# Two-layer transformer trunk with differential attention, gated delta rule and feed-forward blocks

A Trainium2 kernel in Tile, and a series of changes to it. Each change is traced through the code, then its result is given.

The kernel keeps the activations `x` in SBUF and runs attention, a feed-forward block, a gated delta network over `nb` = 4 blocks of `hb` = 4 heads, and a second feed-forward block. `dense` and `dense_tok` stream weights, split them into high and low parts on ScalarE and VectorE, and accumulate on TensorE into the two `dps` tiles. Smaller work such as `keys`, `invert`, `group` and `to_tokens` is written as generators that `tick` advances one step after each weight chunk, in the order in which they were spawned. These steps share four `mp` banks and the tagged slots of pool `gd`. Data dependencies and slot releases come from the tracked tile accesses, while `lnexp` places a table preload ahead of `Ln` and `Exp` activations in `keys` and `group`.

## The inputs

The reference program's inputs, by name, type and shape:

~~~text
x: float32 [1, 256, 2048]
mixer_norm: float32 [2, 2048]
ffn_norm: float32 [2, 2048]
diff_w_qkv: float32 [1, 2048, 6144]
diff_q_norm: float32 [1, 128]
diff_k_norm: float32 [1, 128]
diff_lambda_q1: float32 [1, 128]
diff_lambda_k1: float32 [1, 128]
diff_lambda_q2: float32 [1, 128]
diff_lambda_k2: float32 [1, 128]
diff_subln: float32 [1, 256]
diff_w_o: float32 [1, 2048, 2048]
gdn_w_in: float32 [1, 2048, 12352]
gdn_conv_w: float32 [1, 4, 8192]
gdn_A_log: float32 [1, 32]
gdn_dt_bias: float32 [1, 32]
gdn_norm: float32 [1, 128]
gdn_w_out: float32 [1, 4096, 2048]
ffn_w_up: float32 [2, 2048, 11008]
ffn_conv_w: float32 [2, 3, 11008]
ffn_conv_b: float32 [2, 11008]
ffn_w_down: float32 [2, 5504, 2048]
~~~

## The kernel

This version passes the check below.

~~~python
import math
from collections import deque
from contextlib import ExitStack
import concourse.bass as bass
import concourse.tile as tile
from concourse import mybir
F32 = mybir.dt.float32
F32R = mybir.dt.float32r
AF = mybir.ActivationFunctionType
ALU = mybir.AluOpType
AX = mybir.AxisListType
PSUM = bass.MemoryType.PSUM
DATA = mybir.DependencyInfo(mybir.DependencyClass.Sync, mybir.DependencyReason.DATA)
P = 128
T = 256
D = 2048
KD = D // P
EPS = 1e-6
CK = 4
LNEXP = "natural_log_exp_and_others"
class Trunk:
    def __init__(self, ctx, tc):
        self.tc, self.nc = tc, tc.nc
        nc = self.nc
        self.bg = deque()
        self.cp = ctx.enter_context(tc.tile_pool(name="cp", bufs=1))
        self.wp = ctx.enter_context(tc.tile_pool(name="wp", bufs=2))
        self.sp = ctx.enter_context(tc.tile_pool(name="sp", bufs=2))
        self.dps = ctx.enter_context(tc.tile_pool(name="dps", bufs=2, space=PSUM))
        self.mps = ctx.enter_context(tc.tile_pool(name="mps", bufs=4, space=PSUM))
        self.ones = self.cp.tile([P, P], F32, tag="ones", name="ones")
        nc.vector.memset(self.ones, 1.0)
        self.eps = self.cp.tile([P, 1], F32, tag="eps", name="eps")
        nc.vector.memset(self.eps, EPS)
        self.x = self.cp.tile([P, KD, T], F32, tag="x", name="x")
        self.h = [self.cp.tile([P, 2, T], F32R, tag=f"h{k}", name=f"h{k}") for k in range(KD)]
        self.onesr = self.cp.tile([P, P], F32R, tag="onesr", name="onesr")
        nc.vector.tensor_copy(self.onesr, self.ones)
        self.squares = []
        self.ss = None
        nc.scalar.preload_act_table_set(LNEXP)
    def mp(self):
        return self.mps.tile([P, 512], F32, tag="mp", name="mp")
    def spawn(self, gen):
        self.bg.append(gen)
    def tick(self):
        for g in list(self.bg):
            if next(g, self) is self:
                self.bg.remove(g)
    def weights(self, ap):
        nc = self.nc
        nk, n = ap.shape[1:]
        def tile_(tag, dt, bufs):
            t = self.wp.tile([P, CK * T], dt, tag=tag, name=tag, bufs=bufs)
            return t[:, :nk * n].rearrange("p (k n) -> p k n", n=n)
        raw, hi, lo = tile_("raw", F32, 4), tile_("whi", F32R, 3), tile_("wlo", F32R, 3)
        nc.sync.dma_start(raw, ap)
        nc.scalar.copy(hi, raw)
        nc.vector.tensor_tensor(lo, raw, hi.bitcast(F32), ALU.subtract)
        return hi, lo
    def chunks(self, kt, ck):
        return [(k, min(ck, kt - k)) for k in range(0, kt, ck)]
    def banks(self):
        return self.dps.tile([P, 2, 2 * T], F32, tag="ps", name="ps")
    def dense(self, w, kt, acts, tiles=2):
        nc = self.nc
        ps = self.banks()
        for k0, nk in self.chunks(kt, CK):
            hi, lo = self.weights(w[:, k0:k0 + nk, :])
            for k in range(nk):
                a = acts(k0 + k)
                first, last = k0 + k == 0, k0 + k == kt - 1
                for c in range(tiles):
                    s = slice(c * P, (c + 1) * P)
                    def one():
                        nc.tensor.matmul(ps[:, c, :], hi[:, k, s], a, start=first, stop=last)
                    def two():
                        nc.tensor.matmul(ps[:, c, T:], lo[:, k, s], a[:, 0, :], start=False, stop=False)
                    for f in ((one, two) if first else (two, one)):
                        f()
            self.tick()
        return ps
    def merge(self, ps, u):
        nc = self.nc
        nc.scalar.copy(u, ps[:, :, T:])
        nc.vector.tensor_tensor(u, ps[:, :, :T], u, ALU.add)
        nc.vector.tensor_tensor(u, u, self.rstd.unsqueeze(1).to_broadcast([P, 2, T]), ALU.mult)
    def dense_tok(self, w, kt, acts):
        nc = self.nc
        ps = self.banks()
        for k0, nk in self.chunks(kt, CK // 2):
            hi, lo = self.weights(w[:, k0:k0 + nk, :])
            for k in range(nk):
                a = acts(k0 + k)
                first, last = k0 + k == 0, k0 + k == kt - 1
                for c in range(2):
                    ah, al = (a[:, i, c * P:(c + 1) * P] for i in range(2))
                    nc.tensor.matmul(ps[:, c, :], ah, hi[:, k, :], start=first, stop=False)
                    nc.tensor.matmul(ps[:, c, :], ah, lo[:, k, :], start=False, stop=False)
                    nc.tensor.matmul(ps[:, c, :], al, hi[:, k, :], start=False, stop=last)
            self.tick()
        return ps
    def h_acts(self, k):
        return self.h[k]
    def norm_tile(self, k, gcol):
        nc = self.nc
        xt = self.x[:, k, :]
        hi, lo = self.h[k][:, 0, :], self.h[k][:, 1, :]
        nc.scalar.mul(hi, xt, gcol)
        nc.vector.scalar_tensor_tensor(lo, xt, gcol, hi.bitcast(F32), ALU.mult, ALU.subtract)
        self.squares.append(k)
    def add_squares(self):
        nc = self.nc
        for k in self.squares:
            if self.ss is None:
                self.ss = self.sp.tile([P, T], F32, tag="ss", name="ss", bufs=1)
                nc.scalar.square(self.ss, self.x[:, k, :])
                continue
            sq = self.sp.tile([P, T], F32, tag="sq", name="sq", bufs=2)
            nc.scalar.square(sq, self.x[:, k, :])
            nc.vector.tensor_tensor(self.ss, self.ss, sq, ALU.add)
        self.squares = []
    def norm_stat(self, wait=1):
        nc = self.nc
        r = self.sp.tile([P, T + 2], F32, tag="rstd", name="rstd", bufs=1)
        self.rstd, self.rstdc = r[:, :T], r[:, T:]
        for _ in range(wait):
            yield
        self.add_squares()
        ss, self.ss = self.ss, None
        yield
        ps = self.mp()
        nc.tensor.matmul(ps[:, :T], self.ones, ss, start=True, stop=True)
        for c in range(2):
            nc.tensor.matmul(ps[:, T + c:T + c + 1], ss[:, c * P:(c + 1) * P], self.ones[:, :1], start=True, stop=True)
        m = self.sp.tile([P, T + 2], F32, tag="sq", name="ms", bufs=2)
        nc.vector.tensor_scalar(m, ps[:, :T + 2], 1.0 / D, EPS, ALU.mult, ALU.add)
        nc.scalar.activation(r, m, AF.Ln)
        nc.scalar.activation(r, r, AF.Exp, scale=-0.5)
        nc.vector.tensor_tensor(m, m, r, ALU.mult)
        nc.vector.tensor_tensor(m, m, r, ALU.mult)
        nc.vector.tensor_scalar(m, m, -0.5, 1.5, ALU.mult, ALU.add)
        nc.vector.tensor_tensor(r, r, m, ALU.mult)
    def lnexp(self, inst):
        p = self.nc.scalar.preload_act_table_set(LNEXP)
        self.tc.add_manual_dep(p.ins, inst.ins.name, DATA)
        return self.tc.issue_after(p.ins)
    def conv(self, out, u, taps, bias):
        nc = self.nc
        n = len(taps)
        if bias is None:
            nc.scalar.mul(out, u, taps[n - 1])
        else:
            nc.scalar.activation(out, u, AF.Identity, bias=bias, scale=taps[n - 1])
        for j in range(1, n):
            nc.vector.scalar_tensor_tensor(
                out[:, j:], u[:, :T - j], taps[n - 1 - j], out[:, j:], ALU.mult, ALU.add)
    def rsqrt(self, out, ps, n):
        nc = self.nc
        nc.scalar.activation(out, ps, AF.Ln, bias=self.eps, scale=1.0 / n)
        nc.scalar.activation(out, out, AF.Exp, scale=-0.5)
    def split(self, out, a):
        self.nc.scalar.copy(out[:, 0], a)
        self.nc.vector.tensor_tensor(out[:, 1], a, out[:, 0].bitcast(F32), ALU.subtract)
    def total(self, out, parts):
        n = len(parts)
        for i, p in enumerate(parts):
            for j in range(2):
                last = self.nc.tensor.matmul(out, self.onesr, p[:, j], start=i + j == 0, stop=i + j == n)
        return last
    def add_out(self, blk, ps, done):
        x = self.x[:, 2 * blk:2 * blk + 2, :]
        for i in range(2):
            self.nc.vector.tensor_tensor(x, ps[:, :, i * T:(i + 1) * T], x, ALU.add)
        if done:
            for c in range(2):
                done(2 * blk + c)
            self.add_squares()
    def project(self, w, kt, acts, done):
        for b in range(KD // 2):
            self.add_out(b, self.dense(w[b], kt, acts), done)
    def ffn(self, w_up, w_down, nj, cols_ap, done):
        nc = self.nc
        self.spawn(self.norm_stat())
        with self.tc.tile_pool(name="fp", bufs=1) as fp:
            cols = fp.tile([P, 4, 2, nj], F32, tag="fcols", name="fcols")
            nc.scalar.dma_start(cols, cols_ap)
            acts = []
            for j in range(nj):
                ps = self.dense(w_up[j], KD, self.h_acts)
                c = []
                u = fp.tile([P, 2, T], F32, tag="u", name="u", bufs=2)
                self.merge(ps, u)
                for half in range(2):
                    o = fp.tile([P, T], F32, tag=f"cv{half}", name="cv", bufs=2)
                    c4 = [cols[:, t, half, j:j + 1] for t in range(4)]
                    self.conv(o, u[:, half, :], c4[:3], c4[3])
                    c.append(o)
                nc.scalar.activation(c[1], c[1], AF.Silu)
                a = c[0]
                nc.vector.tensor_tensor(a, c[0], c[1], ALU.mult)
                ac = fp.tile([P, 2, T], F32R, tag=f"ac{j}", name="ac")
                self.split(ac, a)
                acts.append(ac)
            self.project(w_down, nj, lambda k: acts[k], done)
    def attention(self, w_qk, w_v, w_o, nh, dist_ap, ident_ap, qg, kg, lvec, sub, done, lambda_init):
        nc, mp = self.nc, self.mp
        with self.tc.tile_pool(name="at", bufs=1) as at:
            self.spawn(self.norm_stat())
            qgs = at.tile([P, 1], F32, tag="qgs", name="qgs")
            subs = at.tile([P, 2], F32, tag="subs", name="subs")
            lp = at.tile([P, 2], F32, tag="lp", name="lp")
            nlam = at.tile([P, 1], F32, tag="nlam", name="nlam")
            dist = at.tile([P, 384], F32, tag="dist", name="dist")
            ident = at.tile([P, P], F32, tag="ident", name="ident")
            rng = [slice(0, P), slice(P, 384)]
            def prepare():
                yield
                yield
                yield
                nc.sync.dma_start(dist, dist_ap)
                nc.sync.dma_start(ident, ident_ap)
                nc.vector.tensor_scalar(qgs, qg, P ** -0.5, None, ALU.mult)
                nc.vector.tensor_scalar(subs, sub, 1.0 - lambda_init, None, ALU.mult)
                for i in range(2):
                    nc.vector.tensor_tensor(
                        lp[:, i:i + 1], lvec[:, 2 * i:2 * i + 1], lvec[:, 2 * i + 1:2 * i + 2], ALU.mult)
                yield
                pl = mp()
                nc.tensor.matmul(pl[:, :2], self.ones, lp, start=True, stop=True)
                nc.scalar.activation(lp, pl[:, :2], AF.Exp)
                nc.vector.tensor_scalar(nlam, lp[:, 1:2], lp[:, 0:1], -lambda_init, ALU.subtract, ALU.add)
            self.spawn(prepare())
            def squares(r):
                sq = at.tile([P, 2, T], F32, tag="sq", name="sq", bufs=2)
                nc.scalar.square(sq, r)
                sp = at.tile([P, 2, 2, T], F32R, tag="sqp", name="sqp", bufs=3)
                self.split(sp, sq)
                return sp
            def normed(ps, gain):
                r = at.tile([P, 2, T], F32, tag="qkr", name="qkr", bufs=3)
                self.merge(ps, r)
                sq = squares(r)
                qn = at.tile([P, 2, T], F32, tag="qkn", name="qkn", bufs=4)
                def go():
                    yield
                    pn = mp()
                    self.total(pn, [sq])
                    ri = at.tile([P, 2, T], F32, tag="ri", name="ri", bufs=2)
                    self.rsqrt(ri, pn, P)
                    nc.vector.scalar_tensor_tensor(qn, r, gain, ri, ALU.mult, ALU.mult)
                return qn, go()
            def weigh(h, qn, kn, go, aT):
                yield from go
                yield
                slope = 2.0 ** (-8.0 * (h + 1) / nh)
                l = at.tile([P, 2, 2], F32, tag="l", name="l", bufs=2)
                pr = []
                for s in range(2):
                    sc = mp()
                    nc.tensor.matmul(sc[:, rng[0]], qn[:, s, :P], kn[:, s, :P], start=True, stop=True)
                    nc.tensor.matmul(sc[:, rng[1]], qn[:, s, P:], kn[:, s, :], start=True, stop=True)
                    t = at.tile([P, 384], F32, tag="sc", name="sc", bufs=4)
                    nc.vector.scalar_tensor_tensor(t, dist, -slope, sc[:, :384], ALU.mult, ALU.add)
                    nm = at.tile([P, 2], F32, tag="nm", name="nm", bufs=4)
                    for c in range(2):
                        nc.vector.tensor_reduce(nm[:, c:c + 1], t[:, rng[c]], AX.X, ALU.max, negate=True)
                        nc.scalar.activation(t[:, rng[c]], t[:, rng[c]], AF.Exp, bias=nm[:, c:c + 1],
                                             accum_out=l[:, s, c:c + 1])
                    pr.append(t)
                nc.vector.reciprocal(l, l)
                nc.vector.tensor_scalar(l[:, 1, :], l[:, 1, :], nlam, None, ALU.mult)
                for c in range(2):
                    a, b = pr[0][:, rng[c]], pr[1][:, rng[c]]
                    nc.vector.tensor_scalar(a, a, l[:, 0, c:c + 1], None, ALU.mult)
                    nc.vector.scalar_tensor_tensor(a, b, l[:, 1, c:c + 1], a, ALU.mult, ALU.add)
                yield
                yield
                pt = mp()
                for i in range(3):
                    nc.tensor.transpose(pt[:, i * P:(i + 1) * P], pr[0][:, i * P:(i + 1) * P], ident)
                nc.vector.tensor_copy(aT, pt[:, :384])
            outs = []
            def values(h, v, aT):
                yield
                po = mp()
                for e in range(2):
                    o = po[:, e * T:(e + 1) * T]
                    es = slice(e * P, (e + 1) * P)
                    nc.tensor.matmul(o, v[:, 0, es], aT[:, :T], start=True, stop=False)
                    nc.tensor.matmul(o[:, P:], v[:, 1, es], aT[:, T:], start=False, stop=True)
                sq = squares(po.rearrange("p (e t) -> p e t", e=2))
                yield
                pn = mp()
                self.total(pn[:, :T], [sq[:, :, e, :] for e in range(2)])
                ri = at.tile([P, 2, T], F32, tag="ri", name="ori", bufs=2)
                self.rsqrt(ri[:, 0, :], pn[:, :T], 2 * P)
                for e in range(2):
                    on = at.tile([P, T], F32, tag="on", name="on", bufs=2)
                    nc.vector.scalar_tensor_tensor(
                        on, po[:, e * T:(e + 1) * T], subs[:, e:e + 1], ri[:, 0, :], ALU.mult, ALU.mult)
                    ac = at.tile([P, 2, T], F32R, tag=f"ac{h}_{e}", name="ac")
                    self.split(ac, on)
                    outs.append(ac)
            aTs = []
            for h in range(nh):
                qn, go = normed(self.dense(w_qk[h], KD, self.h_acts), qgs)
                self.spawn(go)
                kn, go = normed(self.dense(w_qk[nh + h], KD, self.h_acts), kg)
                aT = at.tile([P, 384], F32, tag=f"aT{h}", name="aT")
                self.spawn(weigh(h, qn, kn, go, aT))
                aTs.append(aT)
            for h in range(0, nh, 2):
                pv = self.dense_tok(w_v[h // 2], KD, self.h_acts)
                v = at.tile([P, 2, 2 * T], F32, tag="v", name="v", bufs=2)
                for c in range(2):
                    nc.scalar.mul(v[:, c, :], pv[:, c, :], self.rstdc[:, c:c + 1])
                for i in range(2):
                    self.spawn(values(h + i, v[:, :, i * T:(i + 1) * T], aTs[h + i]))
            self.project(w_o, 2 * nh, lambda k: self.await_(outs, k), done)
    def await_(self, items, k):
        while len(items) <= k:
            self.tick()
        return items[k]
    def gdn(self, w_gate, w_in, w_z, w_out, nb, hb, gate_ap, const_ap, hot_ap, conv_col, ng, done):
        nc, tc, mp = self.nc, self.tc, self.mp
        nq = nb * hb
        nv = 2 * nq
        gh = min(2, hb)
        gv = 2 * gh
        with tc.tile_pool(name="gd", bufs=1) as gd:
            self.spawn(self.norm_stat())
            con = gd.tile([P, 640], F32, tag="con", name="con")
            nc.sync.dma_start(con, const_ap)
            ident, mask, triu = con[:, :P], con[:, P:512], con[:, 512:640]
            hot = gd.tile([64, nv], F32, tag="hot", name="hot")
            nc.sync.dma_start(hot, hot_ap)
            gp = gd.tile([P, 2, nv], F32, tag="gp", name="gp")
            nc.sync.dma_start(gp, gate_ap)
            eps128 = gd.tile([P, 1], F32, tag="eps128", name="eps128")
            nc.vector.memset(eps128, P * EPS)
            TTs, Tas = [], []
            for i in range(2):
                TTs.append(gd.tile([P, 2 * gv, P], F32, tag=f"TT{i}", name="TT"))
                Tas.append(gd.tile([64, 2 * gv, 64], F32, tag=f"Ta{i}", name="Ta"))
                nc.gpsimd.memset(TTs[i], 0.0)
                nc.gpsimd.memset(Tas[i], 0.0)
            quad = [slice(32 * s, 32 * s + 32) for s in range(4)]
            flat = "p i c -> p (i c)"
            gates = {}
            def lin(ps):
                u = gd.tile([P, 2, T], F32, tag="u", name="u", bufs=2)
                self.merge(ps, u)
                return u
            def convs(u, tiles):
                c = gd.tile([P, 2, T], F32, tag="cv", name="cv", bufs=3)
                for i in range(2):
                    self.conv(c[:, i, :], u[:, i, :], [conv_col(t, tiles[i]) for t in range(4)], None)
                nc.scalar.activation(c, c, AF.Silu)
                return c
            def keys(hq, c, cc, b0, res):
                sq = gd.tile([P, 2, T], F32, tag="qs", name="qs", bufs=2)
                nc.scalar.square(sq, c)
                sp = gd.tile([P, 2, 2, T], F32R, tag="qp", name="qp", bufs=1)
                self.split(sp, sq)
                yield
                yield
                pn = mp()
                with self.lnexp(self.total(pn, [sp])):
                    nc.scalar.activation(sq[:, 0, :], pn[:, :T], AF.Ln, bias=eps128, scale=float(P))
                    nc.scalar.activation(sq[:, 1, :], pn[:, T:], AF.Ln, bias=self.eps, scale=1.0)
                    nc.scalar.activation(sq, sq, AF.Exp, scale=-0.5)
                nc.vector.tensor_tensor(c, c, sq, ALU.mult)
                q, k = c[:, 0, :], c[:, 1, :]
                while "rows" not in gates:
                    yield
                gb = mp()
                ds = []
                for v in range(2):
                    h = 2 * hq + v
                    sel = gd.tile([64, P], F32R, tag="sel", name="sel", bufs=2)
                    nc.gpsimd.tensor_copy(sel, hot[:, h:h + 1].to_broadcast([64, P]))
                    g = gb[:, v * T:(v + 1) * T]
                    nc.tensor.matmul(g, sel, gates["rows"], start=True, stop=True)
                    d = gd.tile([P, 384], F32, tag="d", name="d", bufs=2)
                    gc = gates["col"]
                    nc.vector.scalar_tensor_tensor(
                        d[:, :P], g[:, P:], gc[:, 1, h:h + 1], mask[:, :P], ALU.subtract, ALU.add)
                    nc.vector.scalar_tensor_tensor(
                        d[:, P:], g, gc[:, 0, h:h + 1], mask[:, P:], ALU.subtract, ALU.add)
                    nc.scalar.activation(d, d, AF.Exp)
                    ds.append(d)
                yield
                yield
                prods = []
                for r in (k, q):
                    p = mp()
                    nc.tensor.matmul(p[:, :P], k[:, P:], r[:, P:], start=True, stop=True)
                    nc.tensor.matmul(p[:, P:384], k[:, :P], r, start=True, stop=True)
                    prods.append(p)
                for v in range(2):
                    lt = gd.tile([P, 384], F32, tag="lt", name="lt", bufs=2 * hb)
                    qkt = gd.tile([P, 384], F32, tag="qkt", name="qkt", bufs=2 * hb)
                    nc.vector.tensor_tensor(lt, prods[0][:, :384], ds[v], ALU.mult)
                    nc.vector.tensor_tensor(qkt, prods[1][:, :384], ds[v], ALU.mult)
                    b = b0 + v
                    lv = lt[:, :T].rearrange("p (t c) -> p t c", t=2)
                    for r in quad:
                        nc.gpsimd.tensor_copy(
                            cc[r, :, 2 * b:2 * b + 2].rearrange("p c t -> p t c"), lv[r, :, r])
                    res.append((lt, qkt))
            def invert(cc, lqs, inv):
                while len(lqs) < 2 * hb:
                    yield
                x = gd.tile([P, 32, 32], F32, tag="s4", name="X", bufs=3)
                nc.vector.transpose(x.rearrange(flat), cc.rearrange(flat))
                t = gd.tile([P, 32, 32], F32, tag="s4", name="Ti", bufs=3)
                nc.vector.tensor_scalar(t, x, -1.0, None, ALU.mult)
                nc.vector.memset(t.rearrange(flat)[:, ::33], 1.0)
                for j in range(1, 31):
                    m = 31 - j
                    tmp = gd.tile([P, T], F32, tag="tmp", name="tmp", bufs=1)
                    w = tmp[:, :m * j].rearrange("p (i c) -> p i c", c=j)
                    nc.vector.tensor_tensor(
                        w, x[:, j + 1:, j:j + 1].to_broadcast([P, m, j]),
                        t[:, j:j + 1, :j].to_broadcast([P, m, j]), ALU.mult)
                    nc.vector.tensor_tensor(t[:, j + 1:, :j], t[:, j + 1:, :j], w, ALU.subtract)
                    if j % 3 == 0:
                        yield
                ttc = gd.tile([P, 32, 32], F32, tag="s4", name="ttc", bufs=3)
                nc.vector.transpose(ttc.rearrange(flat), t.rearrange(flat))
                tcc = gd.tile([P, 32, 32], F32, tag="s4", name="tcc", bufs=3)
                nc.vector.transpose(tcc, t.rearrange("p i c -> p c i"))
                inv += [ttc, tcc]
            def levels(TT, Ta, lts, ttc, tcc, m0):
                nm = 2 * len(lts)
                ms = slice(m0, m0 + nm)
                lview = [lt[:, :T].rearrange("p (t c) -> p t c", t=2) for lt in lts]
                def small(n):
                    return mp()[:, :nm * n].rearrange("p (m c) -> p m c", m=nm)
                for s in range(4):
                    nc.gpsimd.tensor_copy(TT[quad[s], :, quad[s]], ttc[quad[s], :, ms].rearrange("p i m -> p m i"))
                for s in range(2):
                    nc.gpsimd.tensor_copy(Ta[quad[s], :, quad[s]], tcc[quad[s], :, ms].rearrange("p c m -> p m c"))
                pp = small(32)
                for s in (0, 2):
                    for m in range(nm):
                        nc.tensor.matmul(pp[quad[s + 1], m, :], lview[m // 2][quad[s], m % 2, quad[s + 1]],
                                         tcc[quad[s], :, m0 + m], start=True, stop=True)
                pc = gd.tile([P, 2 * gv, 32], F32, tag="tmp", name="pc", bufs=1)
                nc.vector.tensor_copy(pc[quad[1]], pp[quad[1]])
                nc.scalar.copy(pc[quad[3]], pp[quad[3]])
                yield
                px = small(32)
                for s in (0, 2):
                    for m in range(nm):
                        nc.tensor.matmul(px[quad[s], m, :], pc[quad[s + 1], m, :], ttc[quad[s + 1], :, m0 + m],
                                         start=True, stop=True)
                py = small(32)
                for m in range(nm):
                    nc.tensor.matmul(py[quad[1], m, :], TT[quad[1], m, quad[1]], pc[quad[1], m, :],
                                     start=True, stop=True)
                nc.vector.tensor_scalar(Ta[quad[1], :, quad[0]], py[quad[1]], -1.0, None, ALU.mult)
                for s in (0, 2):
                    nc.scalar.mul(TT[quad[s], :, quad[s + 1]], px[quad[s]], -1.0)
                yield
                pq = small(64)
                for m in range(nm):
                    nc.tensor.matmul(pq[64:, m, :], lview[m // 2][:64, m % 2, 64:], Ta[:, m, :], start=True, stop=True)
                qs = gd.tile([P, 2 * gv, 64], F32, tag="lq", name="lq", bufs=1)
                nc.vector.tensor_copy(qs[64:], pq[64:])
                yield
                pz = small(64)
                for m in range(nm):
                    nc.tensor.matmul(pz[:64, m, :], qs[64:, m, :], TT[64:, m, 64:], start=True, stop=True)
                nc.vector.tensor_scalar(TT[:64, :, 64:], pz[:64], -1.0, None, ALU.mult)
            def to_tokens(c, vt, g, ready):
                yield
                yield
                p = mp()
                for t in range(2):
                    for i in range(2):
                        nc.tensor.transpose(p[:, (2 * t + i) * P:(2 * t + i + 1) * P], c[:, i, t * P:(t + 1) * P], ident)
                nc.scalar.copy(vt[:, :, g:g + 2, :], p.rearrange("p (t v c) -> p t v c", t=2, v=2))
                ready.append(g)
            def group(gi, gr, lqs, inv, vt, ready, zt, acts):
                TT, Ta = TTs[gi % 2], Tas[gi % 2]
                n = 2 * len(gr)
                while len(inv) < 2:
                    yield
                yield
                sub = lqs[2 * gr[0]:2 * gr[-1] + 2]
                yield from levels(TT, Ta, [lt for lt, _ in sub], *inv, 4 * gr[0])
                while len(ready) < len(gr):
                    yield
                yield
                def prod(terms):
                    p = mp().rearrange("p (v c) -> p v c", c=P)
                    for v in range(n):
                        for i, (l, r) in enumerate(terms):
                            nc.tensor.matmul(p[:, v, :], l(v), r[:, v, :], start=i == 0, stop=i == len(terms) - 1)
                    return p[:, :n, :]
                w0 = gd.tile([P, gv, P], F32, tag="w0", name="w0", bufs=1)
                w1 = gd.tile([P, gv, P], F32, tag="w1", name="w1", bufs=1)
                r1 = gd.tile([P, gv, P], F32, tag="r1", name="r1", bufs=1)
                nc.scalar.copy(w0[:, :n, :], prod([(lambda v: TT[:, 2 * v + 1, :], vt[:, 0])]))
                yield
                yield
                p = prod([(lambda v: sub[v][0][:, T:], w0)])
                nc.vector.tensor_tensor(r1[:, :n, :], vt[:, 1, :n, :], p, ALU.subtract)
                yield
                yield
                nc.scalar.copy(w1[:, :n, :], prod([(lambda v: TT[:, 2 * v, :], r1)]))
                s = gd.tile([P, 2, gv], F32, tag="os", name="os", bufs=2)
                os = []
                for t in range(2):
                    if t == 0:
                        o = prod([(lambda v: sub[v][1][:, P:T], w0)])
                    else:
                        yield
                        yield
                        o = prod([(lambda v: sub[v][1][:, T:], w0), (lambda v: sub[v][1][:, :P], w1)])
                    sq = gd.tile([P, gv, P], F32, tag="qs", name="osq", bufs=2)
                    nc.scalar.square(sq[:, :n, :], o)
                    last = nc.vector.tensor_reduce(s[:, t, :n], sq[:, :n, :], AX.X, ALU.add)
                    os.append(o)
                with self.lnexp(last):
                    self.rsqrt(s[:, :, :n], s[:, :, :n], P)
                ys = []
                for t in range(2):
                    y = zt[:, t]
                    for v in range(n):
                        nc.vector.scalar_tensor_tensor(
                            y[:, v, :], os[t][:, v, :], s[:, t, v:v + 1], y[:, v, :], ALU.mult, ALU.mult)
                    ys.append(y)
                yield
                yield
                for v0 in range(0, n, 2):
                    p = mp()
                    for i in range(2):
                        for t in range(2):
                            a = i * T + t * P
                            nc.tensor.transpose(p[:, a:a + P], ys[t][:, v0 + i, :], ident)
                    oc = gd.tile([P, 2, 2, T], F32R, tag="oc", name="oc", bufs=hb)
                    pv = p.rearrange("p (v t) -> p v t", v=2)
                    nc.scalar.mul(oc[:, :, 0, :], pv, ng)
                    nc.vector.scalar_tensor_tensor(
                        oc[:, :, 1, :], pv, ng, oc[:, :, 0, :].bitcast(F32), ALU.mult, ALU.subtract)
                    acts += [oc[:, i] for i in range(2)]
            def out(b, acts):
                for blk in range(KD // 2):
                    ps = self.dense(w_out[b * (KD // 2) + blk], 2 * hb, lambda k: self.await_(acts, k))
                    self.add_out(blk, ps, done if b == nb - 1 else None)
            pg = self.dense(w_gate, KD, self.h_acts, tiles=1)
            self.spawn(self.gates(gd, pg, nv, gp, ident, triu, gates))
            pend = None
            for b in range(nb):
                heads = range(b * hb, (b + 1) * hb)
                cc = gd.tile([P, 32, 32], F32, tag="s4", name="Cc", bufs=3)
                nc.gpsimd.memset(cc, 0.0)
                lqs, inv = [], []
                for i, hq in enumerate(heads):
                    c = convs(lin(self.dense(w_in[hq * 2], KD, self.h_acts)), (hq, nq + hq))
                    self.spawn(keys(hq, c, cc, 2 * i, lqs))
                self.spawn(invert(cc, lqs, inv))
                groups = [range(i, i + gh) for i in range(0, hb, gh)]
                acts = []
                for gi, gr in enumerate(groups):
                    zt = gd.tile([P, 2, gv, P], F32, tag="vz", name="zt", bufs=3)
                    ps = self.dense_tok(w_z[heads[gr[0]] // 2], KD, self.h_acts)
                    for t in range(2):
                        nc.scalar.activation(zt[:, t].rearrange(flat), ps[:, t, :], AF.Silu,
                                             scale=self.rstdc[:, t:t + 1])
                    vt = gd.tile([P, 2, gv, P], F32, tag="vz", name="vt", bufs=3)
                    ready = []
                    self.spawn(group(gi, gr, lqs, inv, vt, ready, zt, acts))
                    for i in gr:
                        hq = heads[i]
                        c = convs(lin(self.dense(w_in[hq * 2 + 1], KD, self.h_acts)),
                                  (2 * nq + 2 * hq, 2 * nq + 2 * hq + 1))
                        self.spawn(to_tokens(c, vt, 2 * (i - gr[0]), ready))
                    if pend and (gi == 0) == (b < nb - 1):
                        out(*pend)
                        pend = None
                pend = (b, acts)
            out(*pend)
    def gates(self, gd, pg, nv, gp, ident, triu, res):
        nc, mp = self.nc, self.mp
        t0 = gd.tile([P, 4, 2, 64], F32, tag="vz", name="gt0", bufs=3)
        t1 = gd.tile([P, 4, 2, 64], F32, tag="vz", name="gt1", bufs=3)
        y, e, s, r, q = [t[:, :, :2 * nv] for t in (t0[:, 0], t0[:, 1], t0[:, 2], t0[:, 3], t1[:, 0])]
        w = t1[:, 1]
        lin = gd.tile([P, T], F32, tag="tmp", name="glin", bufs=1)
        nc.scalar.copy(lin, pg[:, 0, T:])
        nc.vector.tensor_tensor(lin, pg[:, 0, :T], lin, ALU.add)
        nc.vector.tensor_tensor(lin, lin, self.rstd, ALU.mult)
        yield
        pt = mp()[:, :4 * nv].rearrange("p (t h) -> p t h", t=2)
        for t in range(2):
            nc.tensor.transpose(pt[:, t, :], lin[:2 * nv, t * P:(t + 1) * P], ident[:2 * nv, :2 * nv])
        for t in range(2):
            nc.vector.tensor_scalar(y[:, t, :nv], pt[:, t, :nv], -1.0, None, ALU.mult)
            nc.vector.tensor_tensor(y[:, t, nv:], pt[:, t, nv:], gp[:, 1, :], ALU.add)
        nc.vector.scalar_tensor_tensor(e, y, -1.0, y, ALU.mult, ALU.min)
        nc.scalar.activation(e, e, AF.Exp)
        nc.vector.tensor_scalar(r, e, 2.0, None, ALU.add)
        nc.vector.reciprocal(r, r)
        nc.vector.tensor_tensor(s, e, r, ALU.mult)
        nc.vector.tensor_tensor(r, s, s, ALU.mult)
        nc.vector.tensor_scalar(q, r, 1.0 / 15, None, ALU.mult)
        for k in range(13, 1, -2):
            nc.vector.scalar_tensor_tensor(q, q, 1.0 / k, r, ALU.add, ALU.mult)
        nc.vector.scalar_tensor_tensor(q, q, 1.0, s, ALU.add, ALU.mult)
        nc.vector.tensor_scalar(y, y, 0.0, None, ALU.max)
        nc.vector.scalar_tensor_tensor(q, q, 2.0, y, ALU.mult, ALU.add)
        a = gd.tile([P, nv], F32, tag="ga", name="ga")
        nc.scalar.activation(a, gp[:, 0, :], AF.Exp)
        if nv < 32:
            nc.vector.memset(w, 0.0)
        for t in range(2):
            for d in range(2):
                nc.vector.scalar_tensor_tensor(
                    w[:, t, 32 * d:32 * d + nv], q[:, t, nv:], -1.0, a, ALU.mult, ALU.mult)
        yield
        yield
        yield
        pc = mp()[:, :2 * nv].rearrange("p (t h) -> p t h", t=2)
        nc.tensor.matmul(pc[:, 0, :], triu, w[:, 0, :nv], start=True, stop=True)
        nc.tensor.matmul(pc[:, 1, :], triu, w[:, 1, :nv], start=True, stop=False)
        nc.tensor.matmul(pc[:, 1, :], self.ones, w[:, 0, :nv], start=False, stop=True)
        col = gd.tile([P, 2, nv], F32, tag="gc", name="gc")
        nc.vector.tensor_tensor(col, pc, q[:, :, :nv], ALU.add)
        pr = mp()[:64, :T]
        nc.tensor.matmul(pr[:, :P], w[:, 0, :], triu, start=True, stop=True)
        nc.tensor.matmul(pr[:, P:], w[:, 0, :], self.ones, start=True, stop=False)
        nc.tensor.matmul(pr[:, P:], w[:, 1, :], triu, start=False, stop=True)
        rows = gd.tile([64, T], F32R, tag="grow", name="grow")
        nc.scalar.copy(rows, pr)
        nc.vector.tensor_tensor(rows[32:], pr[32:], rows[32:].bitcast(F32), ALU.subtract)
        res["rows"], res["col"] = rows, col
NH = 8
NJ = 43
NQ = 16
NB, HB = 4, 4
NV = 2 * NQ
def _tiles(a):
    return a.reshape(-1, P).T
def _layout(inputs):
    import numpy as np
    f = np.float32
    x = {k: np.asarray(v) for k, v in inputs.items()}
    col = [
        _tiles(x["mixer_norm"].reshape(-1)), _tiles(x["ffn_norm"].reshape(-1)),
        _tiles(x["diff_q_norm"][0]), _tiles(x["diff_k_norm"][0]),
        _tiles(x["diff_lambda_q1"][0]), _tiles(x["diff_lambda_k1"][0]),
        _tiles(x["diff_lambda_q2"][0]), _tiles(x["diff_lambda_k2"][0]),
        _tiles(x["diff_subln"][0]), _tiles(x["gdn_norm"][0]),
        _tiles(x["gdn_conv_w"].reshape(-1)),
    ]
    def blocks(w, kt, starts):
        w = w.reshape(kt, P, -1)
        return np.stack([np.concatenate([w[:, :, a:a + n] for a, n in s], 2) for s in starts]).transpose(0, 2, 1, 3)
    def pairs(n):
        return [[(T * i, T)] for i in range(n)]
    kd, vd, ff = NQ * P, NV * P, NJ * P
    wi = x["gdn_w_in"][0]
    gin = []
    for h in range(NQ):
        gin += [[(h * P, P), (kd + h * P, P)], [(2 * kd + h * T, T)]]
    gz = [[(2 * kd + vd + h * T, 2 * T)] for h in range(0, NQ, 2)]
    go = x["gdn_w_out"][0].reshape(NB, 2 * HB, P, D // T, T).transpose(0, 3, 2, 1, 4)
    up = [[(j * P, P), (ff + j * P, P)] for j in range(NJ)]
    q, k = np.arange(P)[:, None], np.arange(T)[None]
    dist = []
    for t, n in ((0, P), (1, T)):
        d = np.abs(q + t * P - k[:, :n]).astype(f)
        d[k[:, :n] // 64 > (q + t * P) // 64] = 1e30
        dist.append(d)
    i = np.arange(P)
    later = i[None] >= i[:, None]
    m = np.where(later, f(0), f(-1e30))
    const = [np.eye(P), m, m, np.zeros((P, P)), later]
    fcols = [
        np.concatenate([_tiles(x["ffn_conv_w"][i].reshape(-1)), _tiles(x["ffn_conv_b"][i])], 1).reshape(P, 4, 2, NJ)
        for i in range(2)]
    out = {
        "x": x["x"][0].T.reshape(KD, P, T).transpose(1, 0, 2),
        "cols": np.concatenate(col, 1),
        "w_qk": blocks(x["diff_w_qkv"][0], KD, pairs(2 * NH)),
        "w_v": blocks(x["diff_w_qkv"][0], KD, [[(2 * NH * T + T * h, 2 * T)] for h in range(0, NH, 2)]),
        "w_o": blocks(x["diff_w_o"][0], 2 * NH, pairs(D // T)),
        "dist": np.concatenate(dist, 1),
        "fcols0": fcols[0],
        "fcols1": fcols[1],
        "w_up0": blocks(x["ffn_w_up"][0], KD, up),
        "w_down0": blocks(x["ffn_w_down"][0], NJ, pairs(D // T)),
        "w_gate": np.pad(wi[:, 2 * kd + 2 * vd:], ((0, 0), (0, P - 2 * NV))).reshape(KD, P, P).transpose(1, 0, 2),
        "w_in": blocks(wi, KD, gin),
        "w_z": blocks(wi, KD, gz),
        "w_out": go.reshape(NB * (D // T), P, 2 * HB, T),
        "gate": np.broadcast_to(np.stack([x["gdn_A_log"][0], x["gdn_dt_bias"][0]]), (P, 2, NV)),
        "const": np.concatenate(const, 1).astype(f),
        "hot": np.concatenate([np.eye(NV)] * 2).astype(f),
        "w_up1": blocks(x["ffn_w_up"][1], KD, up),
        "w_down1": blocks(x["ffn_w_down"][1], NJ, pairs(D // T)),
    }
    return {k: np.ascontiguousarray(v) for k, v in out.items()}
def trunk_kernel(tc, a, out):
    nc = tc.nc
    with ExitStack() as ctx:
        t = Trunk(ctx, tc)
        n = a["cols"].shape[1]
        cols = t.cp.tile([P, n], F32, tag="cols", name="cols")
        nc.sync.dma_start(cols[:, :KD], a["cols"][:, :KD])
        for k in range(0, KD, 4):
            nc.scalar.dma_start(t.x[:, k:k + 4, :], a["x"][:, k:k + 4, :])
        pos = [0]
        def take(n):
            pos[0] += n
            return cols[:, pos[0] - n:pos[0]]
        def one(c, i):
            return c[:, i:i + 1]
        mixer, ffn = take(2 * KD), take(2 * KD)
        qg, kg, lvec, sub, ng = take(1), take(1), take(4), take(2), take(1)
        gconv = take(4 * 4 * NQ)
        def then(gain, layer):
            return lambda k: t.norm_tile(k, one(gain, layer * KD + k))
        for k in range(KD):
            then(mixer, 0)(k)
        nc.scalar.dma_start(cols[:, KD:], a["cols"][:, KD:])
        t.attention(a["w_qk"], a["w_v"], a["w_o"], NH, a["dist"], a["const"][:, :P], qg, kg, lvec, sub, then(ffn, 0),
                    0.8 - 0.6 * math.exp(-0.3 * 0))
        t.ffn(a["w_up0"], a["w_down0"], NJ, a["fcols0"], then(mixer, 1))
        t.gdn(a["w_gate"], a["w_in"], a["w_z"], a["w_out"], NB, HB, a["gate"], a["const"], a["hot"],
              lambda tap, tile_: one(gconv, tap * 4 * NQ + tile_), ng, then(ffn, 1))
        t.ffn(a["w_up1"], a["w_down1"], NJ, a["fcols1"],
              lambda k: nc.sync.dma_start(out[:, k, :], t.x[:, k, :]))
def kernel(**inputs):
    import concourse.bacc as bacc
    from concourse.bass_utils import run_bass_kernel_spmd
    arrays = _layout(inputs)
    nc = bacc.Bacc("TRN2", target_bir_lowering=False, num_devices=1)
    aps = {k: nc.dram_tensor(k, v.shape, mybir.dt.from_np(v.dtype), kind="ExternalInput").ap()
           for k, v in arrays.items()}
    out = nc.dram_tensor("out", (P, KD, T), F32, kind="ExternalOutput").ap()
    with tile.TileContext(nc, schedule_with_timeline_sim=True) as tc:
        trunk_kernel(tc, aps, out)
    r = run_bass_kernel_spmd(nc, [arrays], core_ids=[0]).results[0]["out"]
    return r.transpose(1, 0, 2).reshape(1, D, T).transpose(0, 2, 1)
~~~

## The check

Each version is built for the chip and then run in the instruction-level simulator with its race detector on. The run must end, and the outputs must be finite and agree with the reference within bounds. A version can fail by a data race (a PSUM bank conflict among them), a semaphore race, a deadlock, NaN or inf, wrong values, a read of memory that it has not written, or a refusal by the build. The simulator fills memory that was never written with NaN and refuses most reads of bytes that still belong to an earlier tile. Tile gives a tile its slot at its first write; tiles of one tag take their slots in the order in which the code first writes them, while other ready work may be reordered; a deadlock over slots is found when the kernel is built.

## Change 1, to the kernel above

This one passes the check and is taken as given; a later change starts from it.

~~~diff
--- before.py
+++ after.py
@@ -10,7 +10,6 @@
 ALU = mybir.AluOpType
 AX = mybir.AxisListType
 PSUM = bass.MemoryType.PSUM
-DATA = mybir.DependencyInfo(mybir.DependencyClass.Sync, mybir.DependencyReason.DATA)
 P = 128
 T = 256
 D = 2048
@@ -133,7 +132,7 @@
         nc.tensor.matmul(ps[:, :T], self.ones, ss, start=True, stop=True)
         for c in range(2):
             nc.tensor.matmul(ps[:, T + c:T + c + 1], ss[:, c * P:(c + 1) * P], self.ones[:, :1], start=True, stop=True)
-        m = self.sp.tile([P, T + 2], F32, tag="sq", name="ms", bufs=2)
+        m = self.sp.tile([P, T + 2], F32, tag="ms", name="ms", bufs=1)
         nc.vector.tensor_scalar(m, ps[:, :T + 2], 1.0 / D, EPS, ALU.mult, ALU.add)
         nc.scalar.activation(r, m, AF.Ln)
         nc.scalar.activation(r, r, AF.Exp, scale=-0.5)
@@ -141,9 +140,9 @@
         nc.vector.tensor_tensor(m, m, r, ALU.mult)
         nc.vector.tensor_scalar(m, m, -0.5, 1.5, ALU.mult, ALU.add)
         nc.vector.tensor_tensor(r, r, m, ALU.mult)
-    def lnexp(self, inst):
+    def lnexp(self):
         p = self.nc.scalar.preload_act_table_set(LNEXP)
-        self.tc.add_manual_dep(p.ins, inst.ins.name, DATA)
+        self.tc.keep_in_program_order(p)
         return self.tc.issue_after(p.ins)
     def conv(self, out, u, taps, bias):
         nc = self.nc
@@ -166,8 +165,7 @@
         n = len(parts)
         for i, p in enumerate(parts):
             for j in range(2):
-                last = self.nc.tensor.matmul(out, self.onesr, p[:, j], start=i + j == 0, stop=i + j == n)
-        return last
+                self.nc.tensor.matmul(out, self.onesr, p[:, j], start=i + j == 0, stop=i + j == n)
     def add_out(self, blk, ps, done):
         x = self.x[:, 2 * blk:2 * blk + 2, :]
         for i in range(2):
@@ -353,20 +351,21 @@
                 self.merge(ps, u)
                 return u
             def convs(u, tiles):
-                c = gd.tile([P, 2, T], F32, tag="cv", name="cv", bufs=3)
+                c = gd.tile([P, 2, T], F32, tag="cv", name="cv", bufs=2)
                 for i in range(2):
                     self.conv(c[:, i, :], u[:, i, :], [conv_col(t, tiles[i]) for t in range(4)], None)
                 nc.scalar.activation(c, c, AF.Silu)
                 return c
             def keys(hq, c, cc, b0, res):
-                sq = gd.tile([P, 2, T], F32, tag="qs", name="qs", bufs=2)
+                sq = gd.tile([P, 2, T], F32, tag="qs", name="qs", bufs=1)
                 nc.scalar.square(sq, c)
                 sp = gd.tile([P, 2, 2, T], F32R, tag="qp", name="qp", bufs=1)
                 self.split(sp, sq)
                 yield
                 yield
                 pn = mp()
-                with self.lnexp(self.total(pn, [sp])):
+                self.total(pn, [sp])
+                with self.lnexp():
                     nc.scalar.activation(sq[:, 0, :], pn[:, :T], AF.Ln, bias=eps128, scale=float(P))
                     nc.scalar.activation(sq[:, 1, :], pn[:, T:], AF.Ln, bias=self.eps, scale=1.0)
                     nc.scalar.activation(sq, sq, AF.Exp, scale=-0.5)
@@ -509,31 +508,26 @@
                 p = prod([(lambda v: sub[v][0][:, T:], w0)])
                 nc.vector.tensor_tensor(r1[:, :n, :], vt[:, 1, :n, :], p, ALU.subtract)
                 yield
-                yield
                 nc.scalar.copy(w1[:, :n, :], prod([(lambda v: TT[:, 2 * v, :], r1)]))
-                s = gd.tile([P, 2, gv], F32, tag="os", name="os", bufs=2)
-                os = []
+                yield
+                ys = []
                 for t in range(2):
                     if t == 0:
                         o = prod([(lambda v: sub[v][1][:, P:T], w0)])
                     else:
-                        yield
-                        yield
                         o = prod([(lambda v: sub[v][1][:, T:], w0), (lambda v: sub[v][1][:, :P], w1)])
-                    sq = gd.tile([P, gv, P], F32, tag="qs", name="osq", bufs=2)
+                    sq = gd.tile([P, gv, P], F32, tag="qs", name="osq", bufs=1)
                     nc.scalar.square(sq[:, :n, :], o)
-                    last = nc.vector.tensor_reduce(s[:, t, :n], sq[:, :n, :], AX.X, ALU.add)
-                    os.append(o)
-                with self.lnexp(last):
-                    self.rsqrt(s[:, :, :n], s[:, :, :n], P)
-                ys = []
-                for t in range(2):
-                    y = zt[:, t]
+                    s = gd.tile([P, gv], F32, tag="os", name="os", bufs=2)
+                    nc.vector.tensor_reduce(s[:, :n], sq[:, :n, :], AX.X, ALU.add)
+                    with self.lnexp():
+                        self.rsqrt(s[:, :n], s[:, :n], P)
+                    y = gd.tile([P, gv, P], F32, tag="oy", name="oy", bufs=2)
                     for v in range(n):
                         nc.vector.scalar_tensor_tensor(
-                            y[:, v, :], os[t][:, v, :], s[:, t, v:v + 1], y[:, v, :], ALU.mult, ALU.mult)
+                            y[:, v, :], o[:, v, :], s[:, v:v + 1], zt[:, t, v, :], ALU.mult, ALU.mult)
                     ys.append(y)
-                yield
+                    yield
                 yield
                 for v0 in range(0, n, 2):
                     p = mp()
@@ -563,6 +557,8 @@
                     c = convs(lin(self.dense(w_in[hq * 2], KD, self.h_acts)), (hq, nq + hq))
                     self.spawn(keys(hq, c, cc, 2 * i, lqs))
                 self.spawn(invert(cc, lqs, inv))
+                if pend and b < nb - 1:
+                    out(*pend)
                 groups = [range(i, i + gh) for i in range(0, hb, gh)]
                 acts = []
                 for gi, gr in enumerate(groups):
@@ -579,15 +575,14 @@
                         c = convs(lin(self.dense(w_in[hq * 2 + 1], KD, self.h_acts)),
                                   (2 * nq + 2 * hq, 2 * nq + 2 * hq + 1))
                         self.spawn(to_tokens(c, vt, 2 * (i - gr[0]), ready))
-                    if pend and (gi == 0) == (b < nb - 1):
-                        out(*pend)
-                        pend = None
+                if pend and b == nb - 1:
+                    out(*pend)
                 pend = (b, acts)
             out(*pend)
     def gates(self, gd, pg, nv, gp, ident, triu, res):
         nc, mp = self.nc, self.mp
-        t0 = gd.tile([P, 4, 2, 64], F32, tag="vz", name="gt0", bufs=3)
-        t1 = gd.tile([P, 4, 2, 64], F32, tag="vz", name="gt1", bufs=3)
+        t0 = gd.tile([P, 4, 2, 64], F32, tag="u", name="gt0", bufs=2)
+        t1 = gd.tile([P, 4, 2, 64], F32, tag="u", name="gt1", bufs=2)
         y, e, s, r, q = [t[:, :, :2 * nv] for t in (t0[:, 0], t0[:, 1], t0[:, 2], t0[:, 3], t1[:, 0])]
         w = t1[:, 1]
         lin = gd.tile([P, T], F32, tag="tmp", name="glin", bufs=1)
~~~

## Change 2, on top of change 1

~~~diff
--- before.py
+++ after.py
@@ -446,7 +446,7 @@
                     for m in range(nm):
                         nc.tensor.matmul(pp[quad[s + 1], m, :], lview[m // 2][quad[s], m % 2, quad[s + 1]],
                                          tcc[quad[s], :, m0 + m], start=True, stop=True)
-                pc = gd.tile([P, 2 * gv, 32], F32, tag="tmp", name="pc", bufs=1)
+                pc = gd.tile([P, 2 * gv, 32], F32, tag="lp", name="pc", bufs=1)
                 nc.vector.tensor_copy(pc[quad[1]], pp[quad[1]])
                 nc.scalar.copy(pc[quad[3]], pp[quad[3]])
                 yield
@@ -503,7 +503,6 @@
                 w1 = gd.tile([P, gv, P], F32, tag="w1", name="w1", bufs=1)
                 r1 = gd.tile([P, gv, P], F32, tag="r1", name="r1", bufs=1)
                 nc.scalar.copy(w0[:, :n, :], prod([(lambda v: TT[:, 2 * v + 1, :], vt[:, 0])]))
-                yield
                 yield
                 p = prod([(lambda v: sub[v][0][:, T:], w0)])
                 nc.vector.tensor_tensor(r1[:, :n, :], vt[:, 1, :n, :], p, ALU.subtract)
~~~

The change moves `pc` from the `tmp` tag to its own one-slot `lp` tag and removes one yield between the `w0` copy and the product that reads `w0`. Two things are to be checked: whether each `pc` has been read by `px` and `py` before the next `pc` takes the `lp` slot, and whether the product after the removed yield still gets its `mp` bank and a complete `w0`.

`pc` is written by `nc.vector.tensor_copy(pc[quad[1]], pp[quad[1]])` and the ScalarE copy of `quad[3]`; one yield later the same generator traces `px` and `py`, its only readers. They need `ttc`, `TT` and `mp` banks, and no later `pc`. The second group of a block is spawned after the first has left `levels`, so the next `pc` comes after those reads and takes a released slot. The 1,024 bytes of `lp` bring `gd` to 115,040 and all live pools to 212,736, under 208 KiB.

The `w0` copy drains its `mp` bank before the next product needs one of the four. That product reads `w0`, so its matmuls wait for the ScalarE copy through the tracked access; a yield only moves where they are traced.

Counted from the spawn of the last `to_tokens`, `osq` now falls in ticks 8 and 9. The next block's first `keys` holds `qs` in ticks 5 to 7; its second starts in tick 9, behind `group`. Neither `osq` lies between a `keys` square and its preload.

Verdict: it passes the check.

Result: the version passed the check.

## Change 3, to the kernel above

~~~diff
--- before.py
+++ after.py
@@ -133,7 +133,7 @@
         nc.tensor.matmul(ps[:, :T], self.ones, ss, start=True, stop=True)
         for c in range(2):
             nc.tensor.matmul(ps[:, T + c:T + c + 1], ss[:, c * P:(c + 1) * P], self.ones[:, :1], start=True, stop=True)
-        m = self.sp.tile([P, T + 2], F32, tag="sq", name="ms", bufs=2)
+        m = self.sp.tile([P, T + 2], F32, tag="ms", name="ms", bufs=1)
         nc.vector.tensor_scalar(m, ps[:, :T + 2], 1.0 / D, EPS, ALU.mult, ALU.add)
         nc.scalar.activation(r, m, AF.Ln)
         nc.scalar.activation(r, r, AF.Exp, scale=-0.5)
@@ -353,13 +353,13 @@
                 self.merge(ps, u)
                 return u
             def convs(u, tiles):
-                c = gd.tile([P, 2, T], F32, tag="cv", name="cv", bufs=3)
+                c = gd.tile([P, 2, T], F32, tag="cv", name="cv", bufs=2)
                 for i in range(2):
                     self.conv(c[:, i, :], u[:, i, :], [conv_col(t, tiles[i]) for t in range(4)], None)
                 nc.scalar.activation(c, c, AF.Silu)
                 return c
             def keys(hq, c, cc, b0, res):
-                sq = gd.tile([P, 2, T], F32, tag="qs", name="qs", bufs=2)
+                sq = gd.tile([P, 2, T], F32, tag="qs", name="qs", bufs=1)
                 nc.scalar.square(sq, c)
                 sp = gd.tile([P, 2, 2, T], F32R, tag="qp", name="qp", bufs=1)
                 self.split(sp, sq)
@@ -447,7 +447,7 @@
                     for m in range(nm):
                         nc.tensor.matmul(pp[quad[s + 1], m, :], lview[m // 2][quad[s], m % 2, quad[s + 1]],
                                          tcc[quad[s], :, m0 + m], start=True, stop=True)
-                pc = gd.tile([P, 2 * gv, 32], F32, tag="tmp", name="pc", bufs=1)
+                pc = gd.tile([P, 2 * gv, 32], F32, tag="lp", name="pc", bufs=1)
                 nc.vector.tensor_copy(pc[quad[1]], pp[quad[1]])
                 nc.scalar.copy(pc[quad[3]], pp[quad[3]])
                 yield
@@ -520,7 +520,7 @@
                         yield
                         yield
                         o = prod([(lambda v: sub[v][1][:, T:], w0), (lambda v: sub[v][1][:, :P], w1)])
-                    sq = gd.tile([P, gv, P], F32, tag="qs", name="osq", bufs=2)
+                    sq = gd.tile([P, gv, P], F32, tag="qs", name="osq", bufs=1)
                     nc.scalar.square(sq[:, :n, :], o)
                     last = nc.vector.tensor_reduce(s[:, t, :n], sq[:, :n, :], AX.X, ALU.add)
                     os.append(o)
@@ -528,10 +528,10 @@
                     self.rsqrt(s[:, :, :n], s[:, :, :n], P)
                 ys = []
                 for t in range(2):
-                    y = zt[:, t]
+                    y = gd.tile([P, gv, P], F32, tag="oy", name="oy", bufs=2)
                     for v in range(n):
                         nc.vector.scalar_tensor_tensor(
-                            y[:, v, :], os[t][:, v, :], s[:, t, v:v + 1], y[:, v, :], ALU.mult, ALU.mult)
+                            y[:, v, :], os[t][:, v, :], s[:, t, v:v + 1], zt[:, t, v, :], ALU.mult, ALU.mult)
                     ys.append(y)
                 yield
                 yield
@@ -563,6 +563,8 @@
                     c = convs(lin(self.dense(w_in[hq * 2], KD, self.h_acts)), (hq, nq + hq))
                     self.spawn(keys(hq, c, cc, 2 * i, lqs))
                 self.spawn(invert(cc, lqs, inv))
+                if pend and b < nb - 1:
+                    out(*pend)
                 groups = [range(i, i + gh) for i in range(0, hb, gh)]
                 acts = []
                 for gi, gr in enumerate(groups):
@@ -579,15 +581,14 @@
                         c = convs(lin(self.dense(w_in[hq * 2 + 1], KD, self.h_acts)),
                                   (2 * nq + 2 * hq, 2 * nq + 2 * hq + 1))
                         self.spawn(to_tokens(c, vt, 2 * (i - gr[0]), ready))
-                    if pend and (gi == 0) == (b < nb - 1):
-                        out(*pend)
-                        pend = None
+                if pend and b == nb - 1:
+                    out(*pend)
                 pend = (b, acts)
             out(*pend)
     def gates(self, gd, pg, nv, gp, ident, triu, res):
         nc, mp = self.nc, self.mp
-        t0 = gd.tile([P, 4, 2, 64], F32, tag="vz", name="gt0", bufs=3)
-        t1 = gd.tile([P, 4, 2, 64], F32, tag="vz", name="gt1", bufs=3)
+        t0 = gd.tile([P, 4, 2, 64], F32, tag="u", name="gt0", bufs=2)
+        t1 = gd.tile([P, 4, 2, 64], F32, tag="u", name="gt1", bufs=2)
         y, e, s, r, q = [t[:, :, :2 * nv] for t in (t0[:, 0], t0[:, 1], t0[:, 2], t0[:, 3], t1[:, 0])]
         w = t1[:, 1]
         lin = gd.tile([P, T], F32, tag="tmp", name="glin", bufs=1)
~~~

The change re-divides slots among `ms`, `cv`, `qs` and `pc`, writes `y` to new `oy` tiles, moves the gates tiles to `u`, and moves the calls of `out(*pend)` before or after the group loop. Two things are to be checked: whether `t0` and `t1` release both `u` slots without depending on a later `lin`, and whether the single `qs` slot passes between `keys` and `osq` without a circular wait.

`gates` is spawned after the `w_gate` product, so the four ticks of the first `w_in` `dense` run its steps one to four. Step two first writes both `t0` and `t1`; the first `lin` follows step four. `t0` carries `y`, `e`, `s` and `r`, all last used in step two, so that `lin` takes its slot. `t1` carries `q` and `w`, read until step five by the `triu` and `self.ones` matmuls and the add into `col`. Those need `mp` banks and constants, and no `u` of `lin`. Both slots come free.

A `keys` of the next block writes `sq` just after `osq` of `t` = 0, whose `tensor_reduce` frees the slot. Two ticks later `osq` of `t` = 1 is traced and waits for that `sq`. The dependency that `lnexp` records ties the `keys` preload to the last matmul of `total`, not to `osq`. Its `pn` finds a bank, since only the two `o` tiles are held of four; the keys products drain into `lt` and `qkt`. `Ln`, `Exp` and the multiply then release `qs` without touching `osq`.

Verdict: it passes the check.

Result: the version passed the check.

## Change 4, on top of change 3

~~~diff
--- before.py
+++ after.py
@@ -581,8 +581,9 @@
                         c = convs(lin(self.dense(w_in[hq * 2 + 1], KD, self.h_acts)),
                                   (2 * nq + 2 * hq, 2 * nq + 2 * hq + 1))
                         self.spawn(to_tokens(c, vt, 2 * (i - gr[0]), ready))
-                if pend and b == nb - 1:
-                    out(*pend)
+                    if pend and (gi == 0) == (b < nb - 1):
+                        out(*pend)
+                        pend = None
                 pend = (b, acts)
             out(*pend)
     def gates(self, gd, pg, nv, gp, ident, triu, res):
~~~

The change replaces the call of `out(*pend)` after the group loop with a conditional call inside that loop, followed by `pend = None`, and leaves the call before the loop in place. Two things are to be checked: whether the `oc` tiles in `acts` keep their slots until their last read by `out`, and whether each block's `pend` reaches `out` exactly once over all values of `b`.

Each block makes four `oc` tiles, two per group, and `acts` holds eight views of them; `oc` has `bufs=hb`, four slots. A slot is released only after every traced access of its tile, including reads by any later call of `out`. Those reads need weights and `dps` tiles, and no new `oc`, so a following block's `oc` merely waits. The tiles stay intact until their last read.

With `nb` = 4, block 0 finds `pend` empty. In block 1, `if pend and b < nb - 1:` calls `out` for block 0 and leaves `pend` set. Then at `gi` = 0 the test `(gi == 0) == (b < nb - 1)` is true equal to true, so `out` runs again for block 0 before `pend = None`. Block 2 does the same to block 1. In block 3 only `gi` = 1 satisfies the test, so block 2 goes out once, and the final call sends block 3 once.

`add_out` adds `ps` into `x` on every call. The contributions of blocks 0 and 1 enter the residual twice, and the output values are wrong.

Verdict: it gives wrong values.

Result: the version gave wrong values.

~~~text
output 0 (1, 256, 2048): relative error 3.708e-01 (under 2e-2 is asked for); farthest at (0, 247, 2044): -24.92314338684082 for -5.561118125915527
~~~

## Change 5, on top of change 3

~~~diff
--- before.py
+++ after.py
@@ -133,7 +133,7 @@
         nc.tensor.matmul(ps[:, :T], self.ones, ss, start=True, stop=True)
         for c in range(2):
             nc.tensor.matmul(ps[:, T + c:T + c + 1], ss[:, c * P:(c + 1) * P], self.ones[:, :1], start=True, stop=True)
-        m = self.sp.tile([P, T + 2], F32, tag="ms", name="ms", bufs=1)
+        m = self.sp.tile([P, T + 2], F32, tag="sq", name="ms", bufs=2)
         nc.vector.tensor_scalar(m, ps[:, :T + 2], 1.0 / D, EPS, ALU.mult, ALU.add)
         nc.scalar.activation(r, m, AF.Ln)
         nc.scalar.activation(r, r, AF.Exp, scale=-0.5)
@@ -353,7 +353,7 @@
                 self.merge(ps, u)
                 return u
             def convs(u, tiles):
-                c = gd.tile([P, 2, T], F32, tag="cv", name="cv", bufs=2)
+                c = gd.tile([P, 2, T], F32, tag="cv", name="cv", bufs=3)
                 for i in range(2):
                     self.conv(c[:, i, :], u[:, i, :], [conv_col(t, tiles[i]) for t in range(4)], None)
                 nc.scalar.activation(c, c, AF.Silu)
@@ -447,7 +447,7 @@
                     for m in range(nm):
                         nc.tensor.matmul(pp[quad[s + 1], m, :], lview[m // 2][quad[s], m % 2, quad[s + 1]],
                                          tcc[quad[s], :, m0 + m], start=True, stop=True)
-                pc = gd.tile([P, 2 * gv, 32], F32, tag="lp", name="pc", bufs=1)
+                pc = gd.tile([P, 2 * gv, 32], F32, tag="tmp", name="pc", bufs=1)
                 nc.vector.tensor_copy(pc[quad[1]], pp[quad[1]])
                 nc.scalar.copy(pc[quad[3]], pp[quad[3]])
                 yield
@@ -528,10 +528,10 @@
                     self.rsqrt(s[:, :, :n], s[:, :, :n], P)
                 ys = []
                 for t in range(2):
-                    y = gd.tile([P, gv, P], F32, tag="oy", name="oy", bufs=2)
+                    y = zt[:, t]
                     for v in range(n):
                         nc.vector.scalar_tensor_tensor(
-                            y[:, v, :], os[t][:, v, :], s[:, t, v:v + 1], zt[:, t, v, :], ALU.mult, ALU.mult)
+                            y[:, v, :], os[t][:, v, :], s[:, t, v:v + 1], y[:, v, :], ALU.mult, ALU.mult)
                     ys.append(y)
                 yield
                 yield
~~~

The change returns `ms` to tag `sq`, `cv` to three buffers and `pc` to tag `tmp`, and writes `y` in place into `zt` instead of into `oy`. Two things are to be checked: whether the one `tmp` slot passes between `pc` and the `tmp` tiles of `invert` without a circular wait, and whether `zt` holds its `vz` slot through the transposes without blocking the tiles those transposes need.

`tmp` has one slot of 1,024 bytes, used by `lin` of `gates`, the `tmp` tiles of `invert` and `pc`. `gates` reads its `lin` in its second step, long before `invert`. Each `tmp` of `invert` is written by one VectorE multiply and read by the next subtract, with no yield between. `group` enters `levels` only when `inv` has two entries, so its own block's `invert` is over. The next block's `invert` waits for eight `lqs` entries, while `px` and `py` read `pc` one tick after it is written. They need `mp` banks, `ttc` and `TT`, and no `tmp`.

`zt` keeps its `vz` slot until the transposes, which read `ys` two ticks after the in-place multiply. Reads and writes there cover the same elements. The transposes need `ident` and an `mp` bank, and no `vz` tile; `vt` is released at `r1`, so the second group's `vt` finds one of three slots.

`cv` at three tiles makes `gd` 111,968 bytes, and with 96,704 in `cp`, `wp` and `sp` this stays under about 208 KiB.

Verdict: it passes the check.

Result: the version passed the check.
